# A change to a kernel

A Trainium2 kernel in raw Bass. Each change is traced through the code before it is run; then its result is given, and at the end why.

## The inputs

From the reference program:

~~~python
D_MODEL = 2048
BATCH = 1
SEQ = 256
DEPTH = 2
CHUNK = 64
N_MIXERS = 2
N_A = (DEPTH + N_MIXERS - 1) // N_MIXERS
N_B = DEPTH // N_MIXERS
NORM_EPS = 1e-6
SGU_BLOCK = 128
SGU_WIDTH = 2 * D_MODEL
SGU_GROUPS = 16
SGU_GROUP_DIM = SGU_WIDTH // SGU_GROUPS
MLA_HEADS = 16
Q_LORA_RANK = 448
KV_LORA_RANK = 512
QK_NOPE_DIM = 128
QK_ROPE_DIM = 64
V_HEAD_DIM = 128
MLA_WIDTH = MLA_HEADS * V_HEAD_DIM
ROPE_THETA = 10000.0
Q_BLOCK = 128
DEPTH_2 = 1
HG_HEADS = 8
HG_KDIM = 128
HG_VDIM = 128
HG_QF = HG_HEADS * HG_KDIM
HG_WIDTH = HG_HEADS * HG_VDIM
HG_CHUNK = 64
AT_HEADS = 16
AT_KV_HEADS = 2
AT_HEAD_DIM = 64
AT_GROUP = AT_HEADS // AT_KV_HEADS
AT_WIDTH = AT_HEADS * AT_HEAD_DIM
AT_KV_WIDTH = AT_KV_HEADS * AT_HEAD_DIM
WINDOW = 128
BLOCK = 128
D_FF = 4 * D_MODEL
EPS = 1e-6
SPLIT_SIZES = (HG_QF, HG_QF, HG_WIDTH, HG_WIDTH, AT_WIDTH, AT_KV_WIDTH, AT_KV_WIDTH, D_MODEL, D_MODEL)
D_IN = sum(SPLIT_SIZES)
_drawn_inputs = setup_inputs
def setup_inputs(seed=0):
    out = dict(first_inputs(seed))
    for name, value in second_inputs(seed + 1).items():
        if name != "x":
            out[name + "_2"] = value
    return out
def setup_inputs(seed=0):
    import zlib
    import numpy as np
    out = dict(_drawn_inputs(seed))
    spreads = {}
    factors = {'ada_b': 2.765,
     'sgu_norm_g': 5.411,
     'sgu_b_s': 4.506,
     'mla_q_norm_g': 7.779,
     'mla_kv_norm_g': 3.465,
     'q_norm_2': 3.831,
     'k_norm_2': 5.216,
     'sinks_2': 27.317}
    for name, (base, spread) in spreads.items():
        noise = np.random.default_rng([zlib.crc32(name.encode()), seed]).standard_normal(out[name].shape)
        drawn = base * np.exp(spread * noise) if base else spread * noise
        out[name] = __import__('jax').numpy.asarray(drawn.astype(out[name].dtype))
    for name, factor in factors.items():
        out[name] = (out[name] * factor).astype(out[name].dtype)
    return out
~~~

## The kernel

This version passes the check below. Parts that the changes do not touch are left out, as marked.

~~~python
from contextlib import ExitStack, contextmanager
import concourse.bass as bass
import numpy as np
from concourse import mybir
ALU = mybir.AluOpType
ACT = mybir.ActivationFunctionType
F32 = mybir.dt.float32
F32R = mybir.dt.float32r
BF16 = mybir.dt.bfloat16
U32 = mybir.dt.uint32
AX = mybir.AxisListType.X
P = 128
T = 2
S = 256
D = 2048
KT = D // P
W2 = 4096
NB = 512
EPS = 1e-6
RAWS = 4
CHUNKS = 4
CW = 1024
# ... lines 23 to 27 left out
C_ID, C_TRI, C_ROPE, C_MASK, C_DIST, C_SLOPE, C_END = 0, 128, 256, 512, 896, 1280, 1296
# ... lines 29 to 50 left out
    def __init__(self, base=0):
        self.base, self.each, self.turn = base, 0, None
    def at(self, more=0):
        v = self.base + more
        return v if self.turn is None else self.turn * self.each + v
class Counts:
    def __init__(self):
        self.by = {k: Count() for k in ("raw", "chunk", "acc", "stg", "tg", "ada", "nrm", "dv", "ac", "po", "head", "swa", "hg", "sq", "kept")}
        self.raw, self.chunk, self.acc, self.stg, self.tg, self.ada, self.nrm, self.dv, self.ac, self.po, self.head, self.swa, self.hg, self.sq, self.kept = self.by.values()
@contextmanager
def turns(eng, n, n_turns, **each):
    start = {k: c.base for k, c in n.by.items()}
    with eng.Fori(0, n_turns) as i:
        for k, c in n.by.items():
            c.each, c.turn = each.get(k, 0), i
        yield i
    wrong = {k: c.base - start[k] for k, c in n.by.items() if c.base - start[k] != c.each and not (k == "raw" and c.base == start[k])}
    assert not wrong, wrong
    for k, c in n.by.items():
        c.turn, c.base = None, start[k] + n_turns * c.each
# ... lines 71 to 77 stand in the diff
        return 8 * (g // 2 + 1) + g
    return ADA_HEAD + g + (min(g, MIXED) - EARLY) // 2
def build(nc, d, out):
    ctx = ExitStack()
    with ctx:
        def sb(name, shape, dt=F32):
            return ctx.enter_context(nc.sbuf_tensor(name, shape, dt))
        def sem(name):
            return ctx.enter_context(nc.semaphore(name))
        x = sb("x", [P, T, D])
        a_hi, a_lo = sb("a_hi", [P, KT, S], F32R), sb("a_lo", [P, KT, S], F32R)
        v = sb("v", [P, T, W2])
        y = sb("y", [P, T, D])
        raw = sb("raw", [P, RAWS, 2 * CW])
        hi, lo = sb("hi", [P, CHUNKS, CW], F32R), sb("lo", [P, CHUNKS, CW], F32R)
        stage = sb("stage", [P, T, NB])
        tf = sb("tf", [P, 2, NB])
        acc = sb("acc", [P, NB])
        cst = sb("cst", [P, C_END])
        va, vb = sb("va", [P, A_ROWS]), sb("vb", [P, B_ROWS])
        mod = sb("mod", [P, 2, 48])
        cond = sb("cond", [P, KT])
        hscale = sb("hscale", [P, KT])
        gpost = sb("gpost", [P, KT])
# ... lines 102 to 109 stand in the diff
                return over.enter_context(nc.sbuf_tensor(name, shape, F32))
            qt_all = ov("qt_all", [P, 8, S])
            kt_all = ov("kt_all", [P, 2, S])
            v_at = ov("v_at", [P, T, P])
            rows = ov("rows", [P, 272])
            qt_cur = ov("qt_cur", [P, S])
            swa_s = ov("swa_s", [P, 384])
# ... lines 117 to 119 left out
            h_junk = over.enter_context(nc.sbuf_tensor("h_junk", [P, T, P], BF16))
            h_cum = ov("h_cum", [P, S])
            h_e = ov("h_e", [P, 4, S])
            h_a, h_kt = ov("h_a", [P, T, P]), ov("h_kt", [P, T, P])
            h_s = ov("h_s", [P, 3, P])
            nrm = ov("nrm", [P, 3, T, 18])
            w_nm, w_sum, w_es, w_rec = (ov(k, [P, T]) for k in ("w_nm", "w_sum", "w_es", "w_rec"))
            h_n = ov("h_n", [P, 3, T])
        b_hi, b_lo = sb("b_hi", [P, KT, S], F32R), sb("b_lo", [P, KT, S], F32R)
        h_q, h_f, kdup = h_qf[:, 0, :, :], h_qf[:, 1, :, :], h_qf
# ... lines 130 to 135 stand in the diff
        m_v = y[:, 0, 5 * S:6 * S].rearrange("p (t c) -> p t c", t=T)
        m_s, m_pt = y[:, 1, 0:384], y[:, 1, 384:768]
        m_max, m_sum, m_rec = y[:, 1, 768:770], y[:, 1, 770:772], y[:, 1, 772:774]
        m_t2 = y[:, 1, 1024:1024 + S]
        ident = cst[:, C_ID:C_ID + P]
        tri = cst[:, C_TRI:C_TRI + P]
        ps = ctx.enter_context(nc.psum_tensor("ps", [P, 8, NB], F32))
        landed = [sem(f"raw_landed{k}") for k in range(RAWS)]
        raw_free, hi_ready, lo_ready, chunk_used = (sem(k) for k in ("raw_free", "hi_ready", "lo_ready", "chunk_used"))
        acc_free, stage_free = sem("acc_free"), sem("stage_free")
        small_landed, x_landed, gain_landed, rows_landed = (sem(k) for k in ("small_landed", "x_landed", "gain_landed", "rows_landed"))
        set_up = sem("set_up")
        vec_turned, vec_kept, cond_ready = sem("vec_turned"), sem("vec_kept"), sem("cond_ready")
        ada_acc, ada_summed, ada_kept = sem("ada_acc"), sem("ada_summed"), sem("ada_kept")
        t_turned, t_kept, t_hi, t_lo = (sem(k) for k in ("t_turned", "t_kept", "t_hi", "t_lo"))
        n_ss, n_var, n_sd, n_rstd, n_out = (sem(k) for k in ("n_ss", "n_var", "n_sd", "n_rstd", "n_out"))
        v_ready, ln_done, sp_turned, sp_kept, sp_mixed, vm_act, vm_vec = (sem(k) for k in ("v_ready", "ln_done", "sp_turned", "sp_kept", "sp_mixed", "vm_act", "vm_vec"))
        gain_cols, gate_rows, x_updated = sem("gain_cols"), sem("gate_rows"), sem("x_updated")
        dv_step, ac_step, po_step = sem("dv_step"), sem("ac_step"), sem("po_step")
        c_ready, kr_ready, kr_kept = sem("c_ready"), sem("kr_ready"), sem("kr_kept")
        m_proj, m_evac, m_roped, m_scored, m_maxed, m_exped, m_turned, m_ptk, m_pv, m_rcp, m_out = (
            sem(k) for k in ("m_proj", "m_evac", "m_roped", "m_scored", "m_maxed", "m_exped", "m_turned", "m_ptk", "m_pv", "m_rcp", "m_out"))
        y_ready = sem("y_ready")
        q_cur, w_scored, w_maxed, w_exped, w_turned, w_ptk, w_pv, w_rcp, w_out = (
            sem(k) for k in ("q_cur", "w_scored", "w_maxed", "w_exped", "w_turned", "w_ptk", "w_pv", "w_rcp", "w_out"))
# ... lines 161 to 167 stand in the diff
        block = ctx.enter_context(nc.Block())
        def kslab(w, r, col, width=NB, kts=4):
            return w.rearrange("(k p) n -> p k n", p=P)[:, kts * r:kts * (r + 1), bass.ds(col, width)]
        def load(sp, n, *parts):
            k = n.raw.base % RAWS
            sp.wait_ge(raw_free, n.raw.at(1))
            for place, source, adds in parts:
                sp.dma_start(place(raw[:, k, :]), source).then_inc(landed[k], adds)
            n.raw.base += 1
# ... lines 177 to 183 left out
        def sp_pairs(sp, n, w, col, n_turns, k0=0, slabs=4, ada=None):
            per = 8 * slabs // 4 + (4 if ada is not None else 0)
            with turns(sp, n, n_turns, raw=per) as i:
# ... lines 187 to 190 left out
        def _(sp):
# ... lines 192 to 210 left out
            for i in range(4):
# ... lines 212 to 214 left out
                for b in range(2):
                    load(sp, n, (whole(), kslab(w, i, W2 + b * NB), LAND))
            sp_pairs(sp, n, w, W2 + 2 * NB, 3, ada=(ada1, 0))
            wo = d["sgu_w_out"][0]
            for j, (m, col, k0) in enumerate(((w, 0, 0), (w, 2 * W2, 0), (w, D, 0), (w, 2 * W2 + D, 0), (wo, 0, 0), (wo, 0, 4))):
                b = 3 + 2 * j
                sp_pairs(sp, n, m, col, 2, k0=k0, ada=(ada1, b * NB) if b < 11 else (ada0, 2 * D + (b - 11) * NB))
# ... lines 222 to 235 left out
            with turns(sp, n, 4, raw=8) as i:
                for j in range(4):
                    q0 = i * (4 * 192) + j * 192
                    load(sp, n,
                         (lambda s: whole()(s)[0:112, :, 0:192], uq[:, :, bass.ds(q0, 192)], 16),
                         (lambda s: whole()(s)[0:112, :, 192:224], uq[:, :, bass.ds(q0 + 160, 32)], 16),
                         (lambda s: whole()(s)[0:112, :, 224:256], uq[:, :, bass.ds(q0 + 128, 32)], 16),
                         (lambda s: whole()(s)[:, :, 256:512], ukv[:, :, bass.ds(i * 1024 + j * 256, 256)], 16))
# ... lines 244 to 251 left out
            for half in range(2):
                with turns(sp, n, 4, raw=8) as i:
# ... lines 254 to 268 left out
            for b in range(4):
                sp.wait_ge(stage_free, 2 + STAGED - 8 + 2 * (b + 1))
                sp.dma_start(o[:, :, b * NB:(b + 1) * NB], x[:, :, b * NB:(b + 1) * NB]).then_inc(stored, 16)
            sp.wait_ge(stored, 64)
        def hi_next(act, n, ahead=AHEAD):
            q = n.chunk.base + ahead
            r = raw_of(q)
            here = LAND * (r // RAWS + 1)
            if n.raw.turn is not None:
                here = n.raw.turn * (LAND // RAWS * n.raw.each) + here
            act.wait_ge(landed[r % RAWS], here)
            act.wait_ge(chunk_used, n.chunk.at(ahead + 1))
            nc.scalar.activation(hi[:, q % CHUNKS, :], raw[:, r % RAWS, q % 2 * CW:(q % 2 + 1) * CW],
                                 ACT.Copy).then_inc(hi_ready, 1)
        def act_steps(act, n, k, last=False):
            for s in range(k):
                if not last or s < k - AHEAD:
                    hi_next(act, n)
                n.chunk.base += 1
        def act_result(act, n, dst, func=ACT.Copy, aset=None, width=NB):
            act.wait_ge(chunk_used, n.chunk.at(CHUNKS))
            for t in range(T):
# ... lines 291 to 294 left out
                nc.scalar.activation(to, ps[:, 2 * s + t, 0:width], func).then_inc(acc_free, 1)
# ... lines 296 to 298 left out
        def mla_out(act, n, i, j):
            act.wait_ge(m_pv, n.head.at(1))
            act.wait_ge(m_rcp, n.head.at())
            for t in range(T):
                nc.scalar.activation(v[:, t, bass.ds(i * NB + (D + j * P), P)], ps[:, 6 + t, 384:512], ACT.Copy,
                                     scale=m_rec[:, t:t + 1]).then_inc(m_out, 1)
        def act_pairs(act, n, n_turns, dst, func=ACT.Copy, raws=8, last=False):
            add = dict(raw=raws, chunk=16, acc=4, stg=0 if dst else 4)
            with turns(act, n, n_turns, **add) as i:
                for b in range(2):
                    act_steps(act, n, 8)
                    act_result(act, n, (lambda t: dst(i, b, t)) if dst else None, func)
# ... lines 311 to 325 left out
        def act_root(act, n):
            act.wait_ge(n_var, n.nrm.base + 1)
            if n.nrm.base:
                act.wait_ge(n_rstd, n.nrm.base)
            nc.scalar.activation(sd[:, :], var[:, :], ACT.Sqrt).then_inc(n_sd, 1)
            n.nrm.base += 1
        def act_split(act, n, groups, dst, w=P, scale=None, modulated=False, fresh=False):
            for g in range(groups):
# ... lines 334 to 340 left out
                if g == 0 and not fresh:
                    act.wait_ge(chunk_used, n.chunk.base + CHUNKS)
# ... lines 343 to 345 left out
                    for e in range(2):
                        ins = nc.scalar.activation(dst[0:w, 2 * g + e, :], source[:, e * S:(e + 1) * S], ACT.Copy, scale=scale(2 * g + e))
                ins.then_inc(t_hi, 1)
                n.tg.base += 1
        @block.scalar
        def _(act):
# ... lines 352 to 358 stand in the diff
            act_squares(act, n, lambda t: x[:, t, :])
            act_root(act, n)
            for i in range(4):
                act_split(act, n, 2, a_hi[:, 4 * i:4 * i + 4, :], modulated=True, fresh=True)
                for k in range(4):
                    hi_next(act, n, 0)
# ... lines 365 to 376 stand in the diff
                    gg = 2 * g + e
# ... lines 378 to 384 stand in the diff
            act_blocks_turning(act, n, a_hi, ACT.Copy, lambda b, t: y[:, t, b * NB:(b + 1) * NB])
            act_pairs(act, n, 2, None, raws=12)
            act.wait_ge(stage_free, 2 + n.stg.base)
            act_squares(act, n, lambda t: y[:, t, :])
            act_root(act, n)
            act.wait_ge(x_updated, 1)
# ... lines 391 to 394 left out
            act_result(act, n, lambda t: v[:, t, D:D + 448], width=448)
            act_steps(act, n, 8)
            act_result(act, n, lambda t: v[:, t, D + 448:D + 960])
            act.wait_ge(acc_free, 4 + n.acc.base)
            act_squares(act, n, lambda t: v[:, t, D:D + 448])
            act_root(act, n)
            act_squares(act, n, lambda t: v[:, t, D + 448:D + 960])
# ... lines 402 to 405 left out
            with turns(act, n, 4, raw=8, chunk=16, acc=2, head=4) as i:
                for j in range(4):
                    act_steps(act, n, 1)
                    act.wait_ge(chunk_used, n.chunk.at(CHUNKS + 1))
# ... lines 410 to 425 left out
                act_result(act, n, lambda t: v[:, t, bass.ds(i * NB, NB)], ACT.Silu, aset=0)
            act_split(act, n, 8, b_hi)
            act_pairs(act, n, 2, lambda i, b, t: y[:, t, bass.ds(i * (2 * NB) + b * NB, NB)])
            act.wait_ge(acc_free, 4 + n.acc.base)
# ... lines 430 to 436 left out
            for place, name in rd:
                act.dma_start(place, d[name][0].partition_broadcast(P)).then_inc(rows_landed, 16)
            act.dma_start(lb, d["lb_logits_2"][0].partition_broadcast(P)).then_inc(rows_landed, 16)
# ... lines 440 to 455 left out
            for half in range(2):
                with turns(act, n, 4, raw=8, chunk=16, acc=4, swa=2, hg=1) as i:
                    for e in range(2):
# ... lines 459 to 464 left out
                        nc.scalar.activation(w_es[:, :], w_nm[:, :], ACT.Exp,
                                             bias=rows[:, bass.ds(i * 2 + (256 + 8 * half + e), 1)]).then_inc(w_exped, 1)
# ... lines 467 to 473 left out
                    act.wait_ge(chunk_used, n.chunk.at(CHUNKS))
# ... lines 475 to 480 left out
                    nc.scalar.activation(h_v[:, :, :], part(2), ACT.Copy).then_inc(acc_free, 2)
# ... lines 482 to 526 left out
        def lo_next(dve, n, ahead=AHEAD):
            q = n.chunk.base + ahead
            r = raw_of(q)
            dve.wait_ge(hi_ready, n.chunk.at(ahead + 1))
            nc.vector.tensor_tensor(lo[:, q % CHUNKS, :], raw[:, r % RAWS, q % 2 * CW:(q % 2 + 1) * CW],
                                    hi[:, q % CHUNKS, :].bitcast(F32), ALU.subtract).then_inc(lo_ready, 1)
# ... lines 533 to 538 left out
        def then(dve, n, ins):
            ins.then_inc(dv_step, 1)
            n.dv.base += 1
            dve.wait_ge(dv_step, n.dv.at())
        def ada_sum(dve, n, a, acc=acc):
# ... lines 544 to 559 left out
        def ada_keep(dve, n, layer, col):
            dve.wait_ge(ada_summed, n.ada.at(1))
            nc.vector.tensor_copy(mod[:, layer, bass.ds(col, 4)], ps[:, 7, 0:4]).then_inc(ada_kept, 1)
            n.ada.base += 1
        def dve_steps(dve, n, k, last=False, ada=False):
            for s in range(k):
                if not last or s < k - AHEAD:
                    lo_next(dve, n)
                if ada and n.chunk.base % 4 == 0:
                    ada_sum(dve, n, n.chunk.base // 4 % 4)
                n.chunk.base += 1
        def dve_norm(dve, n, width):
            n.sq.base += 2
            dve.wait_ge(n_ss, n.sq.base)
            nc.vector.tensor_scalar(var[:, :], ss[:, :], 1.0 / width, EPS, ALU.mult, ALU.add).then_inc(n_var, 1)
            dve.wait_ge(n_sd, n.nrm.base + 1)
            nc.vector.reciprocal(rstd[:, :], sd[:, :]).then_inc(n_rstd, 1)
            n.nrm.base += 1
            dve.wait_ge(n_rstd, n.nrm.base)
        def dve_split(dve, n, groups, hi_to, lo_to, w=P, scale=None):
            for g in range(groups):
                dve.wait_ge(t_hi, n.tg.base + 1)
                bank = ps[0:w, 4 + n.tg.base % 2, :]
# ... lines 583 to 592 left out
        def dve_split_modulated(dve, n, groups, hi_to, lo_to, scale, shift):
            def rest(g):
                dve.wait_ge(t_hi, g + 1)
                k = 2 * (g - first)
                nc.vector.tensor_tensor(lo_to[:, k:k + 2, :], tf[:, g % 2, :].rearrange("p (k s) -> p k s", k=2),
                                        hi_to[:, k:k + 2, :].bitcast(F32), ALU.subtract).then_inc(t_lo, 1)
            first = n.tg.base
            for g in range(first, first + groups):
# ... lines 601 to 603 left out
                for e in range(2):
                    k = 2 * (g - first) + e
                    ins = nc.vector.tensor_scalar(tf[:, g % 2, e * S:(e + 1) * S], ps[:, 4 + g % 2, e * S:(e + 1) * S],
                                                  scale(k), shift(k), ALU.mult, ALU.add)
# ... lines 608 to 613 left out
        def dve_pairs(dve, n, n_turns, raws=8, stats=None, ada=None):
            add = dict(raw=raws, chunk=16, acc=4, ada=1 if ada else 0, dv=15 if ada else 0)
            with turns(dve, n, n_turns, **add) as i:
                for b in range(2):
                    dve_steps(dve, n, 8, ada=ada is not None)
                    n.acc.base += 2
                    if stats:
                        stats(i, b)
                if ada:
                    ada_keep(dve, n, ada[0], i * 4 + ada[1])
        def norm_x(dve, n):
            dve_norm(dve, n, D)
            for t in range(T):
                nc.vector.tensor_scalar(y[:, t, :], x[:, t, :], rstd[:, t:t + 1], None, ALU.mult).then_inc(n_out, 1)
        def dve_blocks_turning(dve, n, hi_to, lo_to, ada=None):
            for b in range(4):
                for e in range(2):
                    dve_steps(dve, n, 3, ada=ada is not None)
                    g = 2 * b + e
                    dve_split(dve, n, 1, hi_to[:, 2 * g:2 * g + 2, :], lo_to[:, 2 * g:2 * g + 2, :])
                dve_steps(dve, n, 2, ada=ada is not None)
                n.acc.base += 2
                if ada and b % 2:
                    ada_keep(dve, n, *ada(b // 2))
        def layer_in(dve, n, layer):
            then(dve, n, nc.vector.scalar_tensor_tensor(
                out=hscale[:, :], in0=mod[:, layer, 16:32], scalar=1.0, in1=va[:, A_PRE + 16 * layer:A_PRE + 16 * layer + 16],
                op0=ALU.add, op1=ALU.mult))
            dve_split_modulated(dve, n, 8, a_hi, a_lo, scale=lambda k: hscale[:, k:k + 1], shift=lambda k: mod[:, layer, k:k + 1])
        def layer_out(dve, n, layer):
            dve_norm(dve, n, D)
            dve.wait_ge(gate_rows, layer + 1)
            for t in range(T):
                then(dve, n, nc.vector.scalar_tensor_tensor(out=y[:, t, :], in0=y[:, t, :], scalar=rstd[:, t:t + 1],
                     in1=ps[:, 4:8, :].rearrange("p a b -> p (a b)"), op0=ALU.mult, op1=ALU.mult))
            for t in range(T):
                ins = nc.vector.tensor_tensor(x[:, t, :], x[:, t, :], y[:, t, :], ALU.add)
# ... lines 651 to 655 left out
        def _(dve):
# ... lines 657 to 662 left out
            for i in range(4):
# ... lines 664 to 666 left out
                ada_keep(dve, n, 0, 4 * i)
                for a in range(1, 4):
                    ada_sum(dve, n, a, acc2)
                ada_keep(dve, n, 0, 16 + 4 * i)
                dve.wait_ge(ada_kept, 1 + n.ada.base)
                k4, c4 = slice(4 * i, 4 * i + 4), slice(16 + 4 * i, 20 + 4 * i)
                nc.vector.tensor_tensor(mod[:, 0, k4], mod[:, 0, k4], vb[:, B_ADA + 4 * i:B_ADA + 4 * i + 4], ALU.add)
                then(dve, n, nc.vector.tensor_tensor(mod[:, 0, c4], mod[:, 0, c4], vb[:, B_ADA + 16 + 4 * i:B_ADA + 20 + 4 * i], ALU.add))
                then(dve, n, nc.vector.scalar_tensor_tensor(out=hscale[:, k4], in0=mod[:, 0, c4], scalar=1.0,
                     in1=va[:, A_PRE + 4 * i:A_PRE + 4 * i + 4], op0=ALU.add, op1=ALU.mult))
                dve_split_modulated(dve, n, 2, a_hi[:, k4, :], a_lo[:, k4, :], scale=lambda k: hscale[:, 4 * i + k:4 * i + k + 1],
                                    shift=lambda k: mod[:, 0, 4 * i + k:4 * i + k + 1])
                for k in range(4):
                    lo_next(dve, n, 0)
                    n.chunk.base += 1
            for k in range(AHEAD):
                lo_next(dve, n, k)
            def stats(block):
                dve.wait_ge(acc_free, n.acc.at(4))
# ... lines 686 to 714 stand in the diff
                    gg = 2 * g + e
# ... lines 716 to 722 stand in the diff
            dve_blocks_turning(dve, n, a_hi, a_lo, ada=lambda j: (0, 32 + 4 * j))
            dve_pairs(dve, n, 2, 12, ada=(0, 40))
            dve.wait_ge(ada_kept, 1 + n.ada.base)
            nc.vector.tensor_tensor(mod[:, 0, 32:48], mod[:, 0, 32:48], vb[:, B_ADA + 32:B_ADA + 48], ALU.add)
            then(dve, n, nc.vector.tensor_tensor(mod[:, 1, 0:44], mod[:, 1, 0:44], vb[:, B_ADA + 48:B_ADA + 92], ALU.add))
            gate_cols(dve, n, 0)
            layer_out(dve, n, 0)
            norm_x(dve, n)
            layer_in(dve, n, 1)
            dve_steps(dve, n, 16, ada=True)
            ada_keep(dve, n, 1, 44)
            dve.wait_ge(ada_kept, 1 + n.ada.base)
            then(dve, n, nc.vector.tensor_tensor(mod[:, 1, 44:48], mod[:, 1, 44:48], vb[:, B_ADA + 92:B_ADA + 96], ALU.add))
            n.acc.base += 4
            cq = [v[:, t, D:D + 448] for t in range(T)]
            ckv = [v[:, t, D + 448:D + 960] for t in range(T)]
            dve_norm(dve, n, 448)
            for t in range(T):
                nc.vector.tensor_scalar(cq[t], cq[t], rstd[:, t:t + 1], None, ALU.mult).then_inc(c_ready, 1)
            dve_norm(dve, n, 512)
            for t in range(T):
                nc.vector.tensor_scalar(ckv[t], ckv[t], rstd[:, t:t + 1], None, ALU.mult).then_inc(c_ready, 1)
            dve_steps(dve, n, 2)
            def rotate(bank, c0, to, signal):
                nc.vector.tensor_tensor(m_t[0:64], ps[0:64, bank, c0:c0 + S], cst[0:64, C_ROPE:C_ROPE + S], ALU.mult)
                then(dve, n, nc.vector.tensor_tensor(m_t2[0:64], ps[64:128, bank, c0:c0 + S], cst[64:128, C_ROPE:C_ROPE + S], ALU.mult))
                nc.vector.tensor_tensor(to, m_t[0:64], m_t2[0:64], ALU.add).then_inc(signal, 1)
            dve.wait_ge(chunk_used, n.chunk.base + CHUNKS)
# ... lines 751 to 758 left out
            with turns(dve, n, 4, raw=8, chunk=16, acc=2, head=4, dv=12) as i:
                for j in range(4):
                    dve_steps(dve, n, 1)
                    dve.wait_ge(chunk_used, n.chunk.at(CHUNKS + 1))
# ... lines 763 to 766 left out
                    dve_steps(dve, n, 2)
                    dve.wait_ge(m_scored, n.head.at(1))
                    then(dve, n, nc.vector.scalar_tensor_tensor(out=m_s, in0=ps[:, 6, 0:384], scalar=MLA_SCALE,
                         in1=cst[:, C_MASK:C_MASK + 384], op0=ALU.mult, op1=ALU.add))
                    nc.vector.tensor_reduce(m_t[:, 0:1], m_s[:, 0:P], AX, ALU.max)
                    then(dve, n, nc.vector.tensor_reduce(m_t[:, 1:2], m_s[:, P:3 * P], AX, ALU.max))
                    nc.vector.tensor_scalar(m_max, m_t[:, 0:2], -1.0, None, ALU.mult).then_inc(m_maxed, 1)
                    dve_steps(dve, n, 1)
# ... lines 775 to 779 left out
            dve_pairs(dve, n, 2)
# ... lines 781 to 783 left out
            def head_squares(k):
                h0, h1 = HEADS[k]
                dve.wait_ge(acc_free, n.acc.base + 4)
                sq = v[:, :, W2 - NB:W2 - NB + 64 * (h1 - h0)]
                then(dve, n, nc.vector.tensor_tensor(sq, y[:, :, 64 * h0:64 * h1], y[:, :, 64 * h0:64 * h1], ALU.mult))
                for t in range(T):
                    ins = nc.vector.tensor_reduce(nrm[:, 0, t, h0:h1], sq[:, t, :].rearrange("p (h c) -> p h c", c=64), AX, ALU.add)
                then(dve, n, ins)
                nc.vector.tensor_scalar(nrm[:, 0, :, h0:h1], nrm[:, 0, :, h0:h1], 1.0 / 64, EPS, ALU.mult, ALU.add).then_inc(q_ss, 1)
            def head_norms(k):
                h0, h1 = HEADS[k]
                dve.wait_ge(q_sd, k + 1)
                then(dve, n, nc.vector.reciprocal(nrm[:, 2, :, h0:h1], nrm[:, 1, :, h0:h1]))
# ... lines 797 to 799 left out
                then(dve, n, ins)
# ... lines 801 to 817 left out
            nc.vector.tensor_tensor(oml, lb, lb, ALU.subtract).then_inc(lb_diff, 1)
# ... lines 819 to 829 left out
            nc.vector.tensor_scalar(oml, lb, -1.0, 1.0, ALU.mult, ALU.add).then_inc(lb_ready, 1)
# ... lines 831 to 842 left out
            for half in range(2):
                if half:
                    heads_kept(3, 5)
                with turns(dve, n, 4, raw=8, chunk=16, acc=4, swa=2, hg=1, dv=9) as i:
                    for e in range(2):
# ... lines 848 to 858 left out
                        then(dve, n, nc.vector.tensor_tensor(w_sum[:, :], w_sum[:, :], w_es[:, :], ALU.add))
# ... lines 860 to 862 left out
                        dve_steps(dve, n, 1)
                        n.swa.base += 1
                    n.acc.base += 2
                    dve_steps(dve, n, 2)
                    dve.wait_ge(h_cumk, n.hg.at(1))
                    cum = h_cum[:, :].rearrange("p (c s) -> p c s", s=64)
                    for k, at in ((0, 31), (1, 63)):
                        ins = nc.vector.tensor_tensor(h_d[:, k, :].rearrange("p (c s) -> p c s", s=64), cum,
                                                      cum[:, :, at:at + 1].broadcast_to([P, 4, 64]), ALU.subtract)
# ... lines 872 to 878 left out
                    dve_steps(dve, n, 3)
# ... lines 880 to 885 left out
                    then(dve, n, nc.vector.tensor_copy(h_s[:, 0, :], ps[:, 7, 256:384]))
                    then(dve, n, nc.vector.scalar_tensor_tensor(out=h_s[:, 1, :], in0=h_s[:, 0, :], scalar=h_e[:, 2, 127:128],
                         in1=ps[:, 6, 256:384], op0=ALU.mult, op1=ALU.add))
                    nc.vector.scalar_tensor_tensor(out=h_s[:, 2, :], in0=h_s[:, 1, :], scalar=h_e[:, 2, 191:192],
                                                   in1=ps[:, 7, 384:512], op0=ALU.mult, op1=ALU.add).then_inc(h_st, 1)
                    dve_steps(dve, n, 2)
                    dve.wait_ge(h_sq, 2 * n.hg.at(1))
                    nc.vector.tensor_scalar(h_n[:, 0, :], h_n[:, 0, :], 1.0 / P, EPS, ALU.mult, ALU.add).then_inc(h_v1, 1)
                    dve.wait_ge(h_sd1, n.hg.at(1))
                    then(dve, n, nc.vector.reciprocal(h_n[:, 2, :], h_n[:, 1, :]))
                    dve.wait_ge(h_gn, n.hg.at(1))
                    for t in range(T):
                        ins = nc.vector.scalar_tensor_tensor(out=y[:, t, bass.ds(i * P + half * 512, P)], in0=ps[:, 5, t * P:(t + 1) * P],
# ... lines 899 to 901 left out
                    dve_steps(dve, n, 1)
# ... lines 903 to 905 left out
            dve_steps(dve, n, 32)
            dve_split(dve, n, 8, a_hi, a_lo)
            dve_pairs(dve, n, 2)
            norm_x(dve, n)
            dve_split(dve, n, 8, a_hi, a_lo, scale=lambda k: va[:, A_FFN + k:A_FFN + k + 1])
            dve_pairs(dve, n, 2)
            for c in range(3):
                dve_blocks_turning(dve, n, b_hi, b_lo)
                if c < 2:
                    dve_pairs(dve, n, 2)
            dve_blocks_turning(dve, n, a_hi, a_lo)
            dve_steps(dve, n, 32, last=True)
        def pool_take(pool, n, op):
            for t in range(T):
                pool.wait_ge(acc_free, n.acc.at(5 + t))
# ... lines 921 to 924 left out
        def pool_pairs(pool, n, n_turns, op):
            with turns(pool, n, n_turns, acc=4, stg=4) as i:
                for b in range(2):
                    pool_take(pool, n, lambda t: op(t, lambda base: bass.ds(i * (2 * NB) + (base + b * NB), NB)))
        def tt(out_, a, b, op):
            return nc.gpsimd.tensor_tensor(out_, a, b, op)
        @block.gpsimd
        def _(pool):
# ... lines 933 to 935 left out
            pool.sem_inc(acc_free, 4)
            pool.sem_inc(stage_free, 2)
            for first in (ada_kept, m_pv, h_done, w_scored):
                pool.sem_inc(first, 1)
            pool.sem_inc(m_out, 2)
            pool.sem_inc(w_out, 2)
            nc.gpsimd.memset(tf[:, :, :], 0.0).then_inc(set_up, 1)
# ... lines 943 to 952 stand in the diff
            n.acc.base += 4
            with turns(pool, n, 4, acc=2) as i:
                pool.wait_ge(acc_free, n.acc.at(6))
                for t in range(T):
                    o = v[:, t, bass.ds(i * NB + D, NB)]
                    tt(o, o, v[:, t, bass.ds(i * NB, NB)], ALU.mult).then_inc(y_ready, 1)
# ... lines 959 to 963 left out
            for half in range(2):
                pool.wait_ge(q_kept, (3, 5)[half])
                with turns(pool, n, 4, swa=2, hg=1, po=1, acc=4) as i:
                    pool.wait_ge(w_scored, n.swa.at(1))
                    nc.gpsimd.tensor_copy(qt_cur[:, :], qt_all[:, bass.ds(i + 4 * half, 1), :].rearrange("p a s -> p (a s)")).then_inc(q_cur, 1)
                    n.swa.base += 2
                    cols = bass.ds(i * P + half * 512, P)
                    wide = lambda a: a.unsqueeze(1).broadcast_to([P, T, P])
                    pool.wait_ge(h_in, 3 * n.hg.at() + 1)
                    tt(h_f[:, :, :], h_f[:, :, :], wide(oml[:, cols]), ALU.mult).then_inc(po_step, 1)
                    n.po.base += 1
                    pool.wait_ge(po_step, n.po.at())
                    tt(h_f[:, :, :], h_f[:, :, :], wide(lb[:, cols]), ALU.add).then_inc(h_fg, 1)
                    pool.wait_ge(h_fg, n.hg.at(1))
                    tt(h_k[:, :, :], ones[:, :].unsqueeze(1).broadcast_to([P, T, P]), h_f[:, :, :], ALU.subtract).then_inc(h_kf, 1)
                    pool.wait_ge(h_in, 3 * n.hg.at() + 3)
                    tt(h_gate[:, :, :], h_gate[:, :, :], wide(rows[:, 0:P]), ALU.mult).then_inc(h_gn, 1)
                    n.hg.base += 1
                    n.acc.base += 4
            for b in range(4):
                c = slice(b * NB, (b + 1) * NB)
                pool_take(pool, n, lambda t: tt(v[:, t, c], v[:, t, c], stage[:, t, :], ALU.mult))
            for b in range(4):
                c, e = slice(b * NB, (b + 1) * NB), slice(D + b * NB, D + (b + 1) * NB)
                pool_take(pool, n, lambda t: tt(v[:, t, e], v[:, t, e], stage[:, t, :], ALU.mult))
                pool.wait_ge(stage_free, n.stg.at(2))
                for t in range(T):
                    tt(v[:, t, c], v[:, t, c], v[:, t, e], ALU.add).then_inc(y_ready, 1)
            add_x = lambda t, at: tt(x[:, t, at(0)], x[:, t, at(0)], stage[:, t, :], ALU.add)
            pool_pairs(pool, n, 2, add_x)
            for c in range(5):
                if c < 4:
                    pool_pairs(pool, n, 2, lambda t, at: tt(v[:, t, at(c % 2 * D)], stage[:, t, :], stage[:, t, :], ALU.mult))
# ... lines 997 to 1007 left out
        def pe_chunk(pe, n, x2, s, k0, kts, width, first, last):
            pe.wait_ge(lo_ready, n.chunk.at(1))
            c = n.chunk.base % CHUNKS
# ... lines 1011 to 1016 left out
            n.chunk.base += 1
        def pe_block(pe, n, x2, kts=KT, k0=0, step=2, width=NB, extra=None):
            pe.wait_ge(acc_free, n.acc.at(2))
# ... lines 1020 to 1025 left out
        def pe_ada(pe, n, acc=acc):
            pe.wait_ge(ada_acc, n.ada.at(1))
            pe.wait_ge(ada_kept, n.ada.at(1))
# ... lines 1029 to 1032 left out
        def pe_pairs(pe, n, x2, n_turns, ada=False):
            with turns(pe, n, n_turns, chunk=16, acc=4, ada=int(ada)):
                pe_block(pe, n, x2)
                pe_block(pe, n, x2, extra={6: lambda: pe_ada(pe, n)} if ada else None)
        def pe_turn(pe, n, groups, src, w=P, modulated=False, wait=True):
            for g in range(groups):
# ... lines 1039 to 1043 left out
                for e in range(2):
                    for t in range(T):
                        a = src(t, 2 * g + e)
                        ins = nc.tensor.transpose(ps[0:w, 4 + n.tg.base % 2, e * S + t * P:e * S + (t + 1) * P], a, ident)
# ... lines 1048 to 1051 left out
        def pe_blocks_turning(pe, n, x2, src, ready, ada=False):
            for b in range(4):
                def group(e, b=b):
                    g = 2 * b + e
                    pe.wait_ge(stage_free, 2 + ready + 2 * (b + 1))
                    if n.tg.base >= 2:
                        pe.wait_ge(t_lo, n.tg.base - 1)
                    for e2 in range(2):
                        for t in range(T):
                            ins = nc.tensor.transpose(ps[:, 4 + n.tg.base % 2, e2 * S + t * P:e2 * S + (t + 1) * P], src(t, 2 * g + e2), ident)
                    ins.then_inc(t_turned, 1)
                    n.tg.base += 1
                extra = {2: lambda: group(0), 5: lambda: group(1)}
                if ada and b % 2:
                    extra[6] = lambda: pe_ada(pe, n)
                pe_block(pe, n, x2, extra=extra)
            pe.wait_ge(t_lo, n.tg.base)
        def pe_gate_rows(pe, layer):
            pe.wait_ge(gain_cols, layer + 1)
            for k in range(KT):
                ins = nc.tensor.matmul(ps[:, 4 + k // 4, k % 4 * P:(k % 4 + 1) * P], gpost[:, k:k + 1].broadcast_to([P, P]), ident,
                                       start=True, stop=True)
            ins.then_inc(gate_rows, 1)
        def cols(buf, k0=0):
            return lambda t, k: buf[:, t, k0 + k * P:k0 + (k + 1) * P]
        @block.tensor
        def _(pe):
            n = Counts()
            mm = nc.tensor.matmul
            A, B = (a_hi, a_lo), (b_hi, b_lo)
            pe.wait_ge(small_landed, 160)
            nc.tensor.transpose(ps[:, 4, 0:A_ROWS], tf[0:A_ROWS, 0, 0:P], cst[0:A_ROWS, C_ID:C_ID + A_ROWS])
            nc.tensor.transpose(ps[:, 4, P:P + B_ROWS], tf[0:B_ROWS, 0, P:2 * P], cst[0:B_ROWS, C_ID:C_ID + B_ROWS]).then_inc(vec_turned, 1)
            pe.wait_ge(vec_kept, 2)
            pe.wait_ge(n_out, 2)
            for i in range(4):
                pe_turn(pe, n, 2, cols(y, 4 * i * P), modulated=True, wait=False)
# ... lines 1089 to 1124 stand in the diff
            pe_turn(pe, n, 8, cols(y), modulated=True)
            pe_block(pe, n, A, width=448)
            pe_block(pe, n, A, extra={6: lambda: pe_ada(pe, n)})
            for c in range(2):
                pe.wait_ge(lo_ready, n.chunk.at(1))
                k = n.chunk.base % CHUNKS
                for j in range(8):
# ... lines 1132 to 1135 left out
                n.chunk.base += 1
            pe.wait_ge(c_ready, 4)
            pe_turn(pe, n, 2, lambda t, k: v[:, t, D + 112 * k:D + 112 * (k + 1)], 112)
            pe_turn(pe, n, 2, cols(v, D + 448))
            pe.wait_ge(kr_kept, 1)
            with turns(pe, n, 4, chunk=16, acc=2, head=4):
# ... lines 1142 to 1146 left out
                def turn():
                    pe.wait_ge(m_exped, 2 * n.head.at())
                    for k in range(3):
                        ins = nc.tensor.transpose(ps[:, 7, k * P:(k + 1) * P], m_s[:, k * P:(k + 1) * P], ident)
                    ins.then_inc(m_turned, 1)
                for j in range(4):
                    pe.wait_ge(lo_ready, n.chunk.at(2))
                    c = n.chunk.base
# ... lines 1155 to 1167 left out
                    n.chunk.base += 2
                    if j:
                        turn()
                    else:
                        pe.wait_ge(acc_free, n.acc.at(4))
                    pe_chunk(pe, n, A, 0, 4 * j, 2, NB, j == 0, False)
# ... lines 1174 to 1182 left out
                    pe_chunk(pe, n, A, 0, 4 * j + 2, 2, NB, False, j == 3)
# ... lines 1184 to 1188 left out
            pe_turn(pe, n, 8, cols(v, D))
            pe_pairs(pe, n, B, 2)
            pe_gate_rows(pe, 1)
            pe.wait_ge(n_out, 6)
            pe_turn(pe, n, 8, cols(y))
            def heads_turned(first, last):
                pe.wait_ge(q_normed, 2 if first == 0 else 3)
                for g in range(first, last):
                    if g >= 2:
                        pe.wait_ge(q_kept, g - 1)
                    for e in range(2):
                        for t in range(T):
                            a = y[:, t, (2 * g - 2 + e) * P:(2 * g - 1 + e) * P] if g else kdup[:, t, e, :]
                            ins = nc.tensor.transpose(ps[:, 4 + g % 2, e * S + t * P:e * S + (t + 1) * P], a, ident)
                    ins.then_inc(q_turned, 1)
            pe_block(pe, n, A, step=4, width=256)
            pe_block(pe, n, A)
            pe_block(pe, n, A, extra={5: lambda: heads_turned(0, 3)})
# ... lines 1207 to 1310 left out
~~~

## The check

Each version is built for the chip and then run in the instruction-level simulator with its race detector on. The run must end, and the outputs must be finite and agree with the reference within bounds. A version can fail by a data race, a semaphore race, a deadlock, NaN or inf, wrong values, a read of memory that it has not written, or a refusal by the build. The simulator fills memory that was never written with NaN and refuses most reads of bytes that still belong to an earlier tile.

## Change 1, to the kernel above

~~~diff
--- before.py
+++ after.py
@@ -71,7 +71,7 @@
 ADA_HEAD = 32
 EARLY = 8
 MIXED = 136
-STAGED = 2 * 64
+STAGED = 2 * 60
 def raw_of(chunk):
     g = chunk // 2
     if g < EARLY:
@@ -102,8 +102,9 @@
         ones = sb("ones", [P, 1])
         ss, var, sd, rstd = (sb(k, [P, T]) for k in ("ss", "var", "sd", "rstd"))
         cnt = sb("cnt", [P, T, 8, 6])
-        agg = sb("agg", [P, T, 2])
-        with nc.sbuf_tensor("ws", [P, 16, P], F32) as ws, nc.sbuf_tensor("wt", [P, 16, P], F32) as wt:
+        agg = sb("agg", [P, 2 * T])
+        with nc.sbuf_tensor("ws", [P, 16, P], F32) as ws, nc.sbuf_tensor("wt", [P, 16, P], F32) as wt, \
+                nc.sbuf_tensor("gain", [P, W2], F32) as gain:
             pass
         with ExitStack() as over:
             def ov(name, shape):
@@ -130,6 +131,7 @@
         oml, lb = tf[:, :, :].rearrange("p a b -> p (a b)"), stage[:, :, :].rearrange("p a b -> p (a b)")
         h_d = acc[:, :].rearrange("p (a b) -> p a b", a=2)
         acc2 = stage[:, 0, :]
+        vflat = v[:, :, :].rearrange("p t n -> p (t n)")
         junk = stage[:, :, :].rearrange("p t n -> p (t n)").bitcast(BF16)
         tick = sb("tick", [P, RAWS + 1])
         m_qn, m_kn, m_kr, m_qr, m_t = (y[:, 0, k * S:(k + 1) * S] for k in range(5))
@@ -161,7 +163,8 @@
         h_in, h_fg, h_log, h_turned, h_cumk, h_diff, h_exp, h_prod, h_amm, h_am, h_ktk, h_upd, h_st, h_om, h_sq, h_v1, h_sd1, h_done = (
             sem(f"h_{k}") for k in ("in", "fg", "log", "turned", "cumk", "diff", "exp", "prod", "amm", "am", "ktk", "upd", "st", "om", "sq", "v1", "sd1", "done"))
         q_ss, q_sd, q_normed, q_turned, q_kept, q_rows = (sem(k) for k in ("q_ss", "q_sd", "q_normed", "q_turned", "q_kept", "q_rows"))
-        stored = sem("stored")
+        stored, ws_landed, ln_scaled = sem("stored"), sem("ws_landed"), sem("ln_scaled")
+        vu_done = sem("vu_done")
         lb_diff, lb_exp, h_gn, h_kf = (sem(k) for k in ("lb_diff", "lb_exp", "h_gn", "h_kf"))
         wt_zero, h_a_zero = sem("wt_zero"), sem("h_a_zero")
         lb_ready = sem("lb_ready")
@@ -352,7 +355,7 @@
             n = Counts()
             for t in range(T):
                 act.dma_start(x[:, t, :], d["x"][0, t * P:(t + 1) * P, :]).then_inc(x_landed, 16)
-            act.dma_start(ws[:, :, :], d["sgu_w_s"][0].rearrange("g t s -> t g s")).then_inc(gain_landed, 16)
+            act.dma_start(ws[:, :, :], d["sgu_w_s"][0].rearrange("g t s -> t g s")).then_inc(ws_landed, 16)
             act.wait_ge(vec_kept, 1)
             nc.scalar.activation(cond[:, :], va[:, A_C:A_C + KT], ACT.Silu).then_inc(cond_ready, 1)
             act.wait_ge(x_landed, 32)
@@ -365,12 +368,12 @@
                     n.chunk.base += 1
             for k in range(AHEAD):
                 hi_next(act, n, k)
-            act.dma_start(y[:, :, :].rearrange("p t n -> p (t n)"),
-                          d["sgu_norm_g"][0].partition_broadcast(P)).then_inc(gain_landed, 16)
+            act.dma_start(gain[:, :], d["sgu_norm_g"][0].partition_broadcast(P)).then_inc(gain_landed, 16)
             for b in range(2):
                 act_result(act, n, lambda t: v[:, t, b * NB:(b + 1) * NB], ACT.Gelu)
             act_pairs(act, n, 3, lambda i, b, t: v[:, t, bass.ds(i * (2 * NB) + (b + 2) * NB, NB)], ACT.Gelu, raws=12)
             act_root(act, n)
+            act_pairs(act, n, 2, lambda i, b, t: y[:, t, bass.ds(i * (2 * NB) + b * NB, NB)], ACT.Gelu, raws=12)
             for g in range(8):
                 act.wait_ge(sp_mixed, 2 * g + 1)
                 for e in range(2):
@@ -378,7 +381,6 @@
                     ins = nc.scalar.activation(v[:, 0, gg * S:(gg + 1) * S], ps[:, 4 + g % 2, e * S:(e + 1) * S],
                                                ACT.Identity, bias=vb[:, B_BS + gg:B_BS + gg + 1])
                 ins.then_inc(vm_act, 1)
-            act_pairs(act, n, 2, None, ACT.Gelu, raws=12)
             act_pairs(act, n, 2, None, ACT.Silu, raws=12)
             act_blocks_turning(act, n, b_hi, ACT.Gelu)
             act_pairs(act, n, 2, None, ACT.Silu, raws=12)
@@ -686,29 +688,33 @@
                 for t in range(T):
                     nc.vector.bn_stats(cnt[:, t, bass.ds(block, 1), :], v[:, t, bass.ds(block * NB, NB)])\
                         .then_inc(v_ready, 1)
+            for g in range(4):
+                dve.wait_ge(sp_turned, g + 1)
+                bank = ps[:, 4 + g, :].rearrange("p (g t) -> p g t", g=4)
+                nc.vector.tensor_copy(wt[:, 4 * g:4 * g + 4, 64:128], bank[:, :, 64:128])
+                nc.vector.tensor_copy(wt[0:64, 4 * g:4 * g + 4, 0:64], bank[0:64, :, 0:64]).then_inc(sp_kept, 1)
             for b in range(2):
                 n.acc.base += 2
                 stats(b)
             dve_pairs(dve, n, 3, 12, lambda i, b: stats(i * 2 + (b + 2)), ada=(1, 0))
-            for g in range(4):
-                dve.wait_ge(sp_turned, g + 1)
-                bank = ps[:, 4 + g % 2, :].rearrange("p (g t) -> p g t", g=4)
-                nc.vector.tensor_copy(wt[:, 4 * g:4 * g + 4, 64:128], bank[:, :, 64:128])
-                nc.vector.tensor_copy(wt[0:64, 4 * g:4 * g + 4, 0:64], bank[0:64, :, 0:64]).then_inc(sp_kept, 1)
             dve.wait_ge(v_ready, 16)
             for t in range(T):
-                ins = nc.vector.bn_aggr(agg[:, t, :], cnt[:, t, :, :].rearrange("p a b -> p (a b)"))
+                ins = nc.vector.bn_aggr(agg[:, 2 * t:2 * t + 2], cnt[:, t, :, :].rearrange("p a b -> p (a b)"))
             then(dve, n, ins)
-            nc.vector.tensor_scalar(var[:, :], agg[:, :, 1], 1.0, EPS, ALU.mult, ALU.add).then_inc(n_var, 1)
+            nc.vector.tensor_scalar(var[:, :], agg[:, :].rearrange("p (t k) -> p t k", k=2)[:, :, 1], 1.0, EPS, ALU.mult, ALU.add).then_inc(n_var, 1)
             dve.wait_ge(n_sd, n.nrm.base + 1)
             nc.vector.reciprocal(rstd[:, :], sd[:, :]).then_inc(n_rstd, 1)
             n.nrm.base += 1
             dve.wait_ge(n_rstd, n.nrm.base)
-            dve.wait_ge(gain_landed, 32)
-            grow = y[:, :, :].rearrange("p t n -> p (t n)")
-            for t in range(T):
-                then(dve, n, nc.vector.tensor_scalar(v[:, t, :], v[:, t, :], agg[:, t, 0:1], rstd[:, t:t + 1], ALU.subtract, ALU.mult))
-                nc.vector.tensor_tensor(v[:, t, :], v[:, t, :], grow, ALU.mult).then_inc(ln_done, 1)
+            with turns(dve, n, 2, raw=12, chunk=16, acc=4, ada=1, dv=15) as i:
+                for b in range(2):
+                    for q in range(4):
+                        dve_steps(dve, n, 2, ada=True)
+                        piece = vflat[:, bass.ds(i * W2 + (4 * b + q) * NB, NB)]
+                        nc.vector.tensor_scalar(piece, piece, agg[:, bass.ds(i * 2, 1)], rstd[:, bass.ds(i, 1)],
+                                                ALU.subtract, ALU.mult).then_inc(ln_scaled, 1)
+                    n.acc.base += 2
+                ada_keep(dve, n, 1, i * 4 + 12)
             for g in range(8):
                 dve.wait_ge(sp_mixed, 2 * g + 2)
                 for e in range(2):
@@ -716,7 +722,6 @@
                     ins = nc.vector.tensor_scalar(v[:, 1, gg * S:(gg + 1) * S], ps[:, 6 - 3 * (g % 2), e * S:(e + 1) * S],
                                                   vb[:, B_BS + gg:B_BS + gg + 1], None, ALU.add)
                 ins.then_inc(vm_vec, 1)
-            dve_pairs(dve, n, 2, 12, ada=(1, 12))
             dve_pairs(dve, n, 2, 12, ada=(1, 20))
             dve_blocks_turning(dve, n, b_hi, b_lo, ada=lambda j: (1, 28 + 4 * j))
             dve_pairs(dve, n, 2, 12, ada=(1, 36))
@@ -943,10 +948,21 @@
             nc.gpsimd.memset(ones[:, :], 1.0).then_inc(set_up, 1)
             pool.wait_ge(set_up, 2)
             nc.gpsimd.memset(wt[64:128, :, 0:64], 0.0).then_inc(wt_zero, 1)
-            n.acc.base = 16
+            n.acc.base = 16 + 8
+            pool.wait_ge(wt_zero, 1)
+            pool.wait_ge(gain_landed, 16)
+            with turns(pool, n, 2) as i:
+                for q in range(8):
+                    pool.wait_ge(ln_scaled, i * 8 + (q + 1))
+                    piece = vflat[:, bass.ds(i * W2 + q * NB, NB)]
+                    tt(piece, piece, gain[:, q * NB:(q + 1) * NB], ALU.mult).then_inc(ln_done, 1)
+            pool.wait_ge(vm_act, 8)
             pool.wait_ge(vm_vec, 8)
+            for t in range(T):
+                tt(v[:, t, 0:D], v[:, t, 0:D], y[:, t, :], ALU.mult).then_inc(vu_done, 1)
+            pool.wait_ge(vu_done, 2)
             for c in range(2):
-                for k in range(2):
+                for k in range(c == 0, 2):
                     pool_pairs(pool, n, 2, lambda t, at: tt(v[:, t, at(c * D)], v[:, t, at(c * D)], stage[:, t, :], ALU.mult))
             n.acc.base += 8
             pool_pairs(pool, n, 2, lambda t, at: tt(y[:, t, at(0)], y[:, t, at(0)], stage[:, t, :], ALU.add))
@@ -1089,36 +1105,38 @@
                 pe_ada(pe, n)
                 pe_ada(pe, n, acc2)
                 pe.wait_ge(t_lo, n.tg.base)
+                if i == 3:
+                    pe.wait_ge(ws_landed, 16)
+                    pe.wait_ge(ada_kept, 1 + n.ada.base)
+                    for g in range(4):
+                        for e in range(4):
+                            ins = nc.tensor.transpose(ps[:, 4 + g, e * P:(e + 1) * P], ws[:, 4 * g + e, :], ident)
+                        ins.then_inc(sp_turned, 1)
                 for b in range(2):
                     for c in range(2):
                         pe_chunk(pe, n, A, b, 4 * i + 2 * c, 2, NB, i == c == 0, i == 3 and c == 1)
             n.acc.base += 4
+            pe.wait_ge(sp_kept, 4)
             pe_pairs(pe, n, A, 3, ada=True)
-            pe.wait_ge(gain_landed, 32)
-            for g in range(4):
-                if g >= 2:
-                    pe.wait_ge(sp_kept, g - 1)
-                for e in range(4):
-                    ins = nc.tensor.transpose(ps[:, 4 + g % 2, e * P:(e + 1) * P], ws[:, 4 * g + e, :], ident)
-                ins.then_inc(sp_turned, 1)
-            pe.wait_ge(sp_kept, 4)
+            pe_pairs(pe, n, A, 2, ada=True)
             pe.wait_ge(wt_zero, 1)
             for g in range(8):
                 for t in range(T):
-                    pe.wait_ge(ln_done, t + 1)
+                    pe.wait_ge(ln_done, 8 * (t + 1))
                     if g >= 2:
                         pe.wait_ge((vm_act, vm_vec)[t], g - 1)
                     bank = 4 + g % 2 if t == 0 else 6 - 3 * (g % 2)
+                    if g == t == 1:
+                        pe.wait_ge(acc_free, n.acc.at(4))
                     for e in range(2):
                         k = 2 * g + e
                         ins = mm(ps[:, bank, e * S:(e + 1) * S], wt[:, k, :], v[:, t, k * S:(k + 1) * S], start=True, stop=True)
                     ins.then_inc(sp_mixed, 1)
             pe.wait_ge(vm_vec, 8)
             pe_pairs(pe, n, A, 2, ada=True)
+            pe_blocks_turning(pe, n, A, cols(v), 0, ada=True)
             pe_pairs(pe, n, A, 2, ada=True)
-            pe_blocks_turning(pe, n, A, cols(v), 8, ada=True)
-            pe_pairs(pe, n, A, 2, ada=True)
-            pe_blocks_turning(pe, n, B, cols(v, D), 24, ada=True)
+            pe_blocks_turning(pe, n, B, cols(v, D), 16, ada=True)
             pe_pairs(pe, n, A, 2, ada=True)
             pe_gate_rows(pe, 0)
             pe.wait_ge(n_out, 4)
~~~

### Trace

1. Hunks in order.
- `STAGED` goes from 128 to 120.
- `agg` becomes [P, 4]. A `gain` tensor [P, 4096] F32 opens beside `ws` and `wt`. `vflat` is a new view of `v`.
- New semaphores: `ws_landed`, `ln_scaled`, `vu_done`.
- ACT: `ws` signals `ws_landed`; the gain DMA lands in `gain`; the first u pass writes `y` before the mixing; one staged pass goes.
- DVE: the `wt` copies move ahead of the statistics and read banks 4 to 7; normalising runs in a `turns` loop; one `dve_pairs` goes.
- Pool: base 24, a gain loop, a multiply by `y`, one fewer `pool_pairs`.
- PE: the `ws` transposes move into i == 3, the u pass precedes the mixing, a bank 3 wait is added, and `ready` becomes 0 and 16.

2. Space. `ws` is 16*128*4 = 8 KiB per partition, `wt` 8 KiB, `gain` 16 KiB. All three close before the `over` group opens, and `b_hi` and `b_lo` (16 KiB each) open after that group closes. On stacked allocation the three fill 32 KiB, which `b_hi` and `b_lo` already took, so the peak does not grow. `gain` then aliases `b_lo`.

3. Is `gain` overwritten while Pool reads it? DVE writes `b_lo` in `dve_blocks_turning`, after `t_hi`, which follows PE transposes that wait on `stage_free` above its initial 2. Pool raises that only after `pool.wait_ge(vu_done, 2)`, itself after `vm_act` 8. `vm_act` needs the mixing, and the mixing needs `ln_done` 16, signalled by the very instructions that read `gain`. Closed. The first read of `gain` follows `gain_landed` 16, and one DMA now feeds that semaphore.

4. Early `ws` transposes, banks 4 to 7. At i == 3 PE has waited `t_lo` for `n.tg.base` = 8, so banks 4 and 5 are drained of modulated groups. Bank 7 holds ada sums: `ada_kept` starts at 1, two sums per i give 8, and the wait `1 + n.ada.base` is 9, which is all of them. No printed line uses bank 6 earlier in this phase. `ws_landed` 16 covers the single DMA. DVE takes bank 4 + g after `sp_turned` g + 1 while PE writes the next bank. The chunks after that go to banks 0 to 3, and `pe.wait_ge(sp_kept, 4)` stands before the pairs whose `pe_ada` writes bank 7. `sp_kept` sits on the second copy of each group; the Trainium skill says VectorE's queue is strict FIFO and that a next op starts only when the pipe empties, so the first copy is finished too.

5. Can that order hang? DVE's `lo_next` look-ahead before the copies needs ACT's hi chunks, which need `chunk_used` from PE's chunks at i == 3. PE reaches those after the transposes, whose waits (`t_lo` 8, `ada_kept` 9, `ws_landed`) are met by DVE lines standing before the look-ahead. PE asks for `sp_kept` only after its chunks. No cycle.

6. The normalising loop. Each turn runs 2*4*2 = 16 chunks, sums ada at the four chunks divisible by 4, adds 4 to acc and keeps one ada: the same figures as `dve_pairs` (16, 4, 1, 15). Mod columns are 12 and 16, as in the removed call with `ada=(1, 12)`. Pieces: i=0, q=0 covers 0:512; i=0, b=1, q=3 covers 3584:4096; i=1 starts at 4096, row t=1 of `vflat`. Scalars are `agg` column 0 or 2 (the means) and `rstd` column 0 or 1. `agg` writes are waited on through `then`, `rstd` through `n_rstd`. The var view picks columns 1 and 3. A dynamic slice as a pointer operand already occurs for ACT's `bias=rows[...]`; here DVE gets [P, 1] F32 scalars of one dtype, which the Trainium skill allows.

7. Pool's gain loop. It waits `i * 8 + (q + 1)`: 1 first, 8 at the end of turn 0, 9 to 16 in turn 1. DVE adds 8 per turn, in order, so each value names one piece. Nothing in the loop moves a count, so the `turns` assertion holds with all zeros. Operands are SBUF only, legal for GpSimd. PE waits `8 * (t + 1)`: 8 before t=0 and 16 before t=1, so complete rows are read.

8. ACT writing `y`. Does the old `y`, the normalised x, still have readers? PE's transposes of it come before the chunks whose `chunk_used` `act_result` awaits; matmuls complete in program order. The chunk and weight order is unchanged: u columns 0:D are still loaded fourth in SP's list.

9. Bank 3 in the mixing. g=1, t=1 writes bank 6 - 3 = 3, a result bank. The old sequence placed LayerNorm after the results; the new one has u results in flight. PE's `n.acc.base` is 4 + 12 + 8 = 24, and `acc_free` 28 is the initial 4 plus all 24 results. Later odd groups wait on `vm_vec`, and `pe_pairs` resumes after `vm_vec` 8. ACT writes `y` before awaiting `sp_mixed`, so no cycle arises. Banks 4, 5 and 6 were freed by `sp_kept` 4; bank 7 is not used by the mixing.

10. Pool's `v *= y`. No direct `acc_free` wait guards `y`. The eighth `vm_act` comes from an ACT instruction behind all `y` writes, and the Trainium skill calls ScalarE strict FIFO, so the data has landed. `vm_act` 8 and `vm_vec` 8 guard both rows of `v`. `vu_done` 2 closes the multiply before the staged products. The next ACT write of `y` follows transposes of those products through `stage_free`.

11. Counts. Pool base 24 makes its first take wait 24 + 5 = 29, the first Silu result after 28. `range(True, 2)` runs once for c=0 and twice for c=1, giving 24 + 3*8 = 48, formerly 16 + 4*8 = 48. Staged counts fall by 8: 0 to 8 for Silu c=0, 8 to 16 for Gelu c=1, 16 to 24 for Silu c=1. So `ready` 0 and 16 are right: b=0 waits 4 and 20. `STAGED` 120 matches the loss of 8. PE's sequence pairs, turning, pairs, turning, pairs matches ACT's and DVE's lists. Any absolute `ready` in the omitted feed-forward lines cannot be checked.

12. Banks 4 and 5 after the mixing. PE waits only `vm_vec` itself, but its next transposes there wait `stage_free` 4, behind Pool's `vm_act` 8. Closed.

13. Forecast: no fault found. The riskiest new access is the mixing's write to bank 3 while u results drain, closed by `pe.wait_ge(acc_free, n.acc.at(4))`; the next is Pool's read of `y`, closed by `pool.wait_ge(vm_act, 8)`. What remains is unseen lines using absolute stage counts.

Verdict before the run: it passes the check (chance of passing: 84 in 100).

### Result

The version passed the check.

## Why change 1 passed

A near version failed with a data race:

~~~text
PsumBankConflict: PSUM bank conflict (core 0): PE WRITE(ps) and the earlier Activation READ(ps) both use PSUM bank 3, partitions 0-31, and nothing orders them: the earlier instruction is Activation instruction #140 and engine PE is only synchronized with Activation instructions through #138.
Prior Instruction I-2497 : ACT Activation out=[dt.float32@y_set:R[Activation_tmp_2495][[4096, 128], [1, 512]]] in=[dt.float32@ps_set+1536:[[4096, 128], [1, 512]], 0, 1, 0] func=ActivationFunctionType.Gelu  update:S[acc_free]++1
[cut]
~~~

From that version to this one:

~~~diff
--- before.py
+++ after.py
@@ -1127,4 +1127,6 @@
                         pe.wait_ge((vm_act, vm_vec)[t], g - 1)
                     bank = 4 + g % 2 if t == 0 else 6 - 3 * (g % 2)
+                    if g == t == 1:
+                        pe.wait_ge(acc_free, n.acc.at(4))
                     for e in range(2):
                         k = 2 * g + e
~~~

The riskiest point is the first mixing write to bank 3. The u pass now precedes the mixing, and `act_result` reads `ps[:, 2 * s + t, 0:width]` while PE, at `g == t == 1`, takes bank `6 - 3 * (g % 2)` = 3. At that point `ln_done` brings no order on ACT's last result reads; the new normalising loop waits for no `acc_free`, and the `vm_act`/`vm_vec` wait starts at `g >= 2`.

`pe.wait_ge(acc_free, n.acc.at(4))` closes it. PE's count is 4 + 12 + 8 = 24, so the wait is 28: the initial 4 plus all 24 results.

The near version differs by that wait and its `if`. Its message names a PE write and an ACT Gelu read into `y_set` on bank 3, ACT instruction #140, with PE synchronised only through #138. The read is likely the last u result.

The rule, from the message and the PSUM skill page: two engines on one bank and quadrant must be ordered. In the earlier kernel the u pass came after the mixing, and the v results were ordered by `dve.wait_ge(acc_free, n.acc.at(4))` in `stats`, ahead of `ln_done`. A chip run: not run.

The trace in hindsight. The forecast was right. Step 9 decided it: 28 = 4 + 24, recounted. Step 8 is false in "u columns 0:D are still loaded fourth in SP's list": `(w, 0, 0)` is the first entry of that list, third after the two v loads; the unchanged order stands. Step 4 is false in "a next op starts only when the pipe empties": the Vector page says an op that is not held starts earlier, and both copies start in quadrant 0, so the second is not held. Strict FIFO remains, and the pass shows the checker accepts `sp_kept` on the second copy. Step 11's open doubt about `ready` values in left-out lines is settled for the simulator. Step 5 rests on the left-out value of `AHEAD`, and it is false in saying that `ws_landed` is met by DVE lines: the DMA that ACT issues at its start raises it, which also comes before the look-ahead, so the absence of a cycle stands.

To carry over. When a block whose results go through shared PSUM banks moves ahead of another that borrows one of them, check the borrowing engine's first write for a wait on the last read of that bank.
